# A change to a kernel

A Trainium2 kernel in raw Bass. Each change is traced through the code before it is run; then its result is given, and at the end why.

## The inputs

From the reference program:

~~~python
D_MODEL = 1024
BATCH = 1
SEQ = 512
DEPTH = 1
CHUNK = 64
EPS = 1e-6
GMLP_BLOCK = 128
GMLP_GROUPS = 4
GMLP_GROUP_DIM = 128
GMLP_WIDTH = GMLP_GROUPS * GMLP_GROUP_DIM
HG_HEADS = 8
HG_DK = 128
HG_DV = D_MODEL // HG_HEADS
HG_WIDTH = HG_HEADS * HG_DK
HG_VWIDTH = HG_HEADS * HG_DV
N_BRANCH = 2
D_FF = 4 * D_MODEL
IN_SPLITS = (GMLP_WIDTH, GMLP_WIDTH, HG_WIDTH, HG_WIDTH, HG_VWIDTH, HG_VWIDTH, D_MODEL, D_MODEL)
IN_COLS = sum(IN_SPLITS)
DEPTH_2 = 2
N_EVEN = (DEPTH_2 + 1) // 2
N_ODD = DEPTH_2 // 2
D_FF_2 = 2816
N_MOD = 9
ATT_HEADS = 4
ATT_QK_DIM = 64
ATT_V_DIM = 2 * ATT_QK_DIM
QK_COLS = ATT_HEADS * 2 * ATT_QK_DIM
ATT_WIDTH = ATT_HEADS * ATT_V_DIM
Q_BLOCK = 128
POOL_WINDOWS = (2, 4, 8, 16)
POOL_GROUPS = len(POOL_WINDOWS)
POOL_WIDTH = D_MODEL // 2
POOL_GROUP_DIM = POOL_WIDTH // POOL_GROUPS
AB_IN_WIDTH = 2 * QK_COLS + ATT_WIDTH + POOL_WIDTH
MIX_WIDTH = ATT_WIDTH + POOL_WIDTH
CONV_WIDTH = D_MODEL
CONV_K = 3
_drawn_inputs = setup_inputs
def setup_inputs(seed=0):
    out = dict(first_inputs(seed))
    for name, value in second_inputs(seed + 1).items():
        if name != "x":
            out[name + "_2"] = value
    return out
def setup_inputs(seed=0):
    import zlib
    import numpy as np
    out = dict(_drawn_inputs(seed))
    spreads = {}
    factors = {'gmlp_ln_g': 2.988,
     'gmlp_ln_b': 7.623,
     'hg_norm_g': 2.676,
     'qk_norm_g_2': 8.0,
     'lambda_q1_2': 64.0,
     'lambda_k1_2': 200.0,
     'lambda_q2_2': 4.299,
     'lambda_k2_2': 2.82,
     'subln_g_2': 2.913}
    for name, (base, spread) in spreads.items():
        noise = np.random.default_rng([zlib.crc32(name.encode()), seed]).standard_normal(out[name].shape)
        drawn = base * np.exp(spread * noise) if base else spread * noise
        out[name] = __import__('jax').numpy.asarray(drawn.astype(out[name].dtype))
    for name, factor in factors.items():
        out[name] = (out[name] * factor).astype(out[name].dtype)
    return out
~~~

## The kernel

This version passes the check below. Parts that the changes do not touch are left out, as marked.

~~~python
from contextlib import ExitStack
import concourse.bass as bass
from concourse import mybir
F32 = mybir.dt.float32
F32R = mybir.dt.float32r
I32 = mybir.dt.int32
U8 = mybir.dt.uint8
ALU = mybir.AluOpType
ACT = mybir.ActivationFunctionType
AX = mybir.AxisListType
ds = bass.ds
P = 128
EPS = 1e-6
class Steps:
    def __init__(self, sem, names, reps=1, base=0):
        self.sem, self.names, self.base, self.per = sem, list(names), base, len(names)
        assert len(set(self.names)) == self.per
        self.end = base + reps * self.per
        self.place = {n: k for k, n in enumerate(self.names)}
        self.cursor = 0
    def one(self, name):
        assert self.names[self.cursor % self.per] == name, (name, self.names[self.cursor % self.per])
        self.cursor += 1
        return 1
    def after(self, name, i=0):
        k = self.base + self.place[name] + 1
        return k + i * self.per if isinstance(i, int) else i * self.per + k
    def before(self, i=0):
        return self.base + i * self.per if isinstance(i, int) else i * self.per + self.base
# ... lines 30 to 37 left out
):
    _, S, D = x.shape
    DK = D // P
    NT = S // P
    PAN = 2 * P
# ... lines 43 to 48 left out
    QUADS = DK // 2
    HALVES = [64, 32, 16, 8, 4, 2, 1]
    LV = len(HALVES)
    MODS = w_ada_2.shape[2] // P
# ... lines 53 to 84 left out
    with ctx:
# ... lines 86 to 94 left out
        def sem(name):
            return ctx.enter_context(nc.semaphore(name))
# ... lines 97 to 113 left out
        ident = sb("ident", [P, P], F32)
        causal = sb("causal", [P, P], F32)
        cols = sb("cols", [P, 112], F32)
        mod = sb("mod", [P, 2, MODS], F32)
        b_cols = sb("b_cols", [P, 2, MODS], F32)
# ... lines 119 to 140 left out
        x_in = ar("x_in", [P, NT, D], F32, 0)
        vec_rows = ar("vec_rows", [P, P], F32, 16)
        b_rows = ar("b_rows", [MODS, 2, P], F32, 17)
# ... lines 144 to 147 left out
        sq_mix = ar("sq_mix", [P, 2, QUADS, S], F32, 32)
# ... lines 149 to 157 left out
        def level_scores(v):
            if v == LV:
                return pm[:, 0:2, :].rearrange("p b (t n) -> p (b t) n", n=P)
            return pm[:, (v + 2) % 4, :].rearrange("p (t n) -> p t n", n=P // 2)
        def per_head(buf):
            return buf[:, :, :].rearrange("p a n -> p (a n)")[:, 0:2 * 768].rearrange("p (h n) -> p h n", h=2)
        eq = per_head(de)
        sc = per_head(ql)
        kd = nt[:, :, 0:384]
        plain_ssq, plain_rstd = ev[:, 1, 0:S], ev[:, 1, S:2 * S]
        gm_in = nt
        gu = ar("gu", [P, GW // P, S], F32, 48)
        gv = ar("gv", [P, NT, GW], F32, 56)
        gy = ar("gy", [P, GW // P, S], F32, 64)
        ws_t = ar("ws_t", [P, 4, P], F32, 72)
        bn = ar("bn", [P, NT, 6], F32, 74)
        mv = ar("mv", [P, NT, 2], F32, 75)
        ada_in = ar("ada_in", [P, 2, AQ], F32, 0)
        ada_acc = ar("ada_acc", [P, AQ], F32, 18)
        ada_tr = ar("ada_tr", [P, AQ], F32, 27)
        ada_red = ar("ada_red", [P, AQ // 32], F32, 36)
        quarter_cols = ar("quarter_cols", [P, 4, P], F32, 80)
        qk = ar("qk", [P, 8, S], F32, 0)
        vv = ar("vv", [P, NT, S], F32, 16)
        pu = ar("pu", [P, 4, S], F32, 24)
        pr = ar("pr", [P, 2, 2, S], F32, 32)
        wt = ar("wt", [P, 2, S], F32, 40)
        pool_m = ar("pool_m", [P, 4, P], F32, 44)
        lam_in = ar("lam_in", [P, 4, 64], F32, 46)
        lam_pr = ar("lam_pr", [P, 64], F32, 47)
        cv = ar("cv", [P, 2, S + 2], F32, 0)
        cy = ar("cy", [P, 2, S], F32, 6)
        po = ctx.enter_context(nc.psum_tensor("po", [P, 2, 2, S], F32))
        pm = ctx.enter_context(nc.psum_tensor("pm", [P, 4, S], F32))
        raw_landed = [sem("raw_landed0"), sem("raw_landed1")]
        hi_done = sem("weight_hi_act")
# ... lines 194 to 200 stand in the diff
        masks_ready = sem("masks_ready")
        ada_landed = [sem("ada_landed0"), sem("ada_landed1")]
        gm_landed = sem("gm_landed")
        at_landed = sem("at_landed")
        query_landed = [sem("query_landed0"), sem("query_landed1")]
        stored = [sem("stored0"), sem("stored1")]
        s_pre_pe, s_pre_dve, s_pre_act = sem("pre_pe"), sem("pre_dve"), sem("pre_act")
        s_pre_pool = sem("pre_pool")
        s_n_act, s_n_dve, s_n_pe = sem("norm_act"), sem("norm_dve"), sem("norm_pe")
        s_fin_dve = sem("final_norm_dve")
        s_tail_pe, s_tail_dve = sem("tail_half_pe"), sem("tail_half_dve")
        s_r_act, s_r_dve = sem("gates_act"), sem("gates_dve")
        s_h_act, s_h_dve, s_h_pe = sem("hg_act"), sem("hg_dve"), sem("hg_pe")
        s_g_act, s_g_dve, s_g_pe = sem("gm_act"), sem("gm_dve"), sem("gm_pe")
        s_m_act, s_m_dve = sem("mix_act"), sem("mix_dve")
        s_f_act, s_f_dve, s_ada = sem("ff_act"), sem("ff_dve"), sem("ada_dve")
        s_asum, s_mod_pe, s_mod = sem("ada_sums"), sem("modulation_pe"), sem("modulation_dve")
        s_mods = sem("mods")
        s_win = sem("windows_pool")
        s_w_act, s_w_dve = sem("ffn_act"), sem("ffn_dve")
# ... lines 221 to 230 stand in the diff
        rows = [nt[:, 0, :], nt[:, 1, :], ev[:, 0, 0:S], ev[:, 0, S:2 * S], ev[:, 1, 0:S], ev[:, 1, S:2 * S],
                hid[:, 0:S], hid[:, S:2 * S]]
        TAIL = ["ffn", "01", "02", "10", "11", "12"]
        H = [slice(0, S // 2), slice(S // 2, S)]
        tail_pe, tail_dve = Steps(s_tail_pe, TAIL), Steps(s_tail_dve, TAIL)
        norm_act, norm_dve, norm_pe = {}, {}, {}
# ... lines 237 to 243 stand in the diff
                ba = norm_act[name].end
                names = [f"t{k}{half}" for half in "ab" for k in range(DK)] + [f"lo{k}" for k in range(DK)]
                norm_dve[name] = Steps(s_n_dve, names, base=bd)
                bd = norm_dve[name].end
                norm_pe[name] = Steps(s_n_pe, ["suma", "sumb"], base=bp)
                bp = norm_pe[name].end
                continue
            if name in TAIL:
                names = [f"sq{k}" for k in range(DK - 1)] + ["sq7a", "lna", "rstda", "hi0a", "hi1a", "sq7b"]
                names += ["hi2a", "hi3a", "lnb", "hi4a", "rstdb", "hi5a", "hi6a", "hi7a"]
                names += [f"hi{k}b" for k in range(DK)]
                norm_act[name] = Steps(s_n_act, names, base=ba)
                ba = norm_act[name].end
                names = [f"add{k}" for k in range(DK - 1)] + [f"t{k}{half}" for half in "ab" for k in range(DK)]
                names += [f"lo{k}" for k in range(DK)]
                norm_dve[name] = Steps(s_n_dve, names, base=bd)
                bd = norm_dve[name].end
                norm_pe[name] = Steps(s_n_pe, ["suma", "sumb"], base=bp)
                bp = norm_pe[name].end
                continue
            names = [f"sq{k}" for k in range(DK)] + ["ln", "rstd"] + [f"hi{k}" for k in range(DK)]
            names += ["plain_ln", "plain_rstd"] if name == "00" else []
            norm_act[name] = Steps(s_n_act, names, base=ba)
            ba = norm_act[name].end
            names = [f"add{k}" for k in range(DK - 2)] + ["t0"]
            for k in range(1, DK):
                names += [f"t{k}", f"lo{k - 1}"]
            names += [f"lo{DK - 1}"]
            norm_dve[name] = Steps(s_n_dve, names, base=bd)
            bd = norm_dve[name].end
            norm_pe[name] = Steps(s_n_pe, ["sum"] + (["plain_sum"] if name == "00" else []), base=bp)
            bp = norm_pe[name].end
        fin_dve = Steps(s_fin_dve, ["sqg", "sqe", "sum6", "sum7"] + [f"p{k}" for k in range(DK)]
                        + [f"x{k}" for k in range(DK)])
        fr_act = Steps(s_r_act, ["e", "l", "eq", "lq", "rq", "k", "qc", "E0"], reps=PAIRS)
        fr_dve = Steps(s_r_dve, ["a", "lf", "t"] + [f"cum{j}" for j in range(2 * NT)]
# ... lines 280 to 352 left out
                    "rs30", "p30", "w30", "y2", "mx32", "rs31", "p31", "w31", "mx33", "rs32", "p32", "w32", "yl2",
                    "rs33", "p33", "w33"]
        names_p += ["ss3"]
        names_a += ["sqo3", "lno3", "rso3", "yh3"]
        names_d += ["y3", "yl3"]
        names = []
        for g, w in enumerate(WIN):
            for m in range(w.bit_length() - 1):
                names += [f"pa{g}{m}", f"pb{g}{m}"]
            names += [f"pd{g}", f"pm{g}", f"pf{g}"]
        win_pool = Steps(s_win, names)
        at_act, at_dve, at_pe = Steps(s_a_act, names_a), Steps(s_a_dve, names_d), Steps(s_a_pe, names_p)
        cv_act = Steps(s_c_act, ["hi"], reps=PAIRS)
        cv_dve = Steps(s_c_dve, ["z"] + [f"{n}{it}{b}" for it in range(PAIRS) for n in ("y0", "y1", "y2", "lo")
                                         for b in range(2) if not (n == "lo" and b)])
        out_pe = Steps(s_o_pe, ["t0", "t1", "t2", "h0", "t3a", "t3b"])
        out_dve = Steps(s_o_dve, ["e0", "e1", "x6", "e2", "x7a", "x7b", "e3b"])
        C_MIX, C_FFN, C_FINAL, C_NG, C_CONV, C_PS, C_C, C_SUB, C_HG, C_QG = 0, 8, 16, 24, 72, 96, 100, 108, 109, 110
        def norm_cols(name):
            plain = {"mix": C_MIX, "ffn": C_FFN}
            if name in plain:
                return cols[:, plain[name]:plain[name] + DK], zero8[:, :]
            if name == "00":
                return pair_gain[:, :], mod[:, 0, 0:DK]
            l, j = int(name[0]), int(name[1])
            return mgain[:, 3 * l + j, :], mod[:, l, 3 * j * DK:(3 * j + 1) * DK]
        AHEAD = [8, 12, 17, 22, 27, 32, 37, 42, 51, 55, 59]
        x_unit = {"ffn": U_OUT, "00": U_FF + 8 * FFG - 4,
                  "01": U_FFN[0, 0, len(GROUPS) - 1] + GROUPS[-1], "02": U_ABO,
                  "10": U_FFN[0, 1, len(GROUPS) - 1] + GROUPS[-1],
                  "11": U_FFN[1, 0, len(GROUPS) - 1] + GROUPS[-1], "12": U_CO}
        def taken(eng, un, banks=2):
            s = un % 2
            eng.wait_ge(out_taken[s], un - s + 2 + banks)
        def wait_x(eng, name, k):
            taken(eng, x_unit[name] + k // 2, k % 2 + 1)
# ... lines 389 to 398 stand in the diff
                kc = src.shape[1]
                dst = w_raw[:, slot, 0:kc * PAN].rearrange("p (k n) -> p k n", k=kc)
                sp.dma_start(dst, src).then_inc(raw_landed[slot], 16)
            def view(w):
                return w.rearrange("(k p) n -> p k n", p=P)
            win = view(w_in[0])
            for h, landed in enumerate((first_landed, raw_landed[0])):
                c = slice(h * DK // 2, (h + 1) * DK // 2)
                sp.dma_start(w_raw[:, 0, h * UNIT // 2:(h + 1) * UNIT // 2].rearrange("p (k n) -> p k n", k=DK // 2),
                             win[:, c, ZF:ZF + PAN]).then_inc(landed, 16)
            for k, o in enumerate((ZQ, ZO, ZI)):
                load((k + 1) % 2, 2 * k if k else None, win[:, :, o:o + PAN])
            with sp.Fori(1, PAIRS) as i:
                for k, o in enumerate((ZF, ZQ, ZO, ZI)):
                    load(k % 2, at(i, 8, 2 * (U_HG + k) - 2), win[:, :, ds(i * PAN + o, PAN)])
            for k, o in enumerate((ZU, ZU + PAN, ZV, ZV + PAN)):
                load(k % 2, 2 * (U_GM + k) - 2, win[:, :, o:o + PAN])
            wua, wub = view(w_up_a[0]), view(w_up_b[0])
            with sp.Fori(1, PAIRS + 1) as i:
                for k, (w, o) in enumerate(((win, GB), (wub, 0), (win, GA), (wua, 0))):
                    load(k % 2, at(i, 8, 2 * (U_MIX + k - 4) - 2), w[:, :, ds(i * PAN + (o - PAN), PAN)])
            def square(w, u0, n=4):
                v = view(w)
                with sp.Fori(0, n // 2) as i:
                    for k in range(2):
                        load(k, at(i, 4, 2 * (u0 + k) - 2), v[:, :, ds(i * 2 * PAN + k * PAN, PAN)])
            square(w_out[0], U_OUT)
            wf1 = view(w_ff1[0])
            wf2 = w_ff2[0].rearrange("(g k p) n -> g p k n", p=P, k=DK)
            with sp.Fori(0, FFG) as g:
                for k in range(4):
                    load(k % 2, at(g, 16, 2 * (U_FF + k) - 2), wf1[:, :, ds(g * D + k * PAN, PAN)])
                for k in range(4):
                    load(k % 2, at(g, 16, 2 * (U_FF + 4 + k) - 2),
                         wf2[ds(g, 1), :, :, k * PAN:(k + 1) * PAN].rearrange("g p k n -> p (g k) n"))
            def ffn(l, j):
                vg, vu = view(ffn_wg_2[l, j]), view(ffn_wu_2[l, j])
                r0 = 0
                for g, n in enumerate(GROUPS):
                    u0 = U_FFN[l, j, g]
                    with sp.Fori(0, n // 2) as i:
                        load(0, at(i, 4, 2 * u0 - 2), vg[:, :, ds(i * PAN + r0, PAN)])
                        load(1, at(i, 4, 2 * u0), vu[:, :, ds(i * PAN + r0, PAN)])
                    square(ffn_wd_2[l, j, r0:r0 + n * P, :], u0 + n)
# ... lines 443 to 446 left out
            def load_heads(slot, un, h):
                sp.wait_ge(lo_done, 2 * un - 2)
                dst = w_raw[:, slot, :].rearrange("p (k two n) -> p k two n", k=DK, two=2)
                sp.dma_start(dst[:, :, 0, :], wqk[:, :, 0, h * P:(h + 1) * P]).then_inc(query_landed[slot], 16)
                sp.dma_start(dst[:, :, 1, :], wqk[:, :, 1, h * P:(h + 1) * P]).then_inc(raw_landed[slot], 16)
# ... lines 452 to 459 left out
            square(w_out_ab_2[0], U_ABO)
# ... lines 461 to 463 left out
            with sp.Fori(1, PAIRS // 2 + 1) as i:
# ... lines 465 to 467 left out
            square(w_out_c_2[0], U_CO)
            ffn(1, 1)
            for v in range(3):
                sp.wait_ge(s_o_dve, out_dve.after(f"e{v}"))
                sp.dma_start(out[0, :, v * PAN:(v + 1) * PAN].rearrange("(t p) d -> p t d", p=P),
                             ev[:, v % 2, :].rearrange("p (t d) -> p t d", t=NT)).then_inc(stored[v % 2], 16)
            sp.wait_ge(s_o_dve, out_dve.after("e3b"))
            sp.dma_start(out[0, S // 2:S, 3 * PAN:4 * PAN].rearrange("(t p) d -> p t d", p=P),
                         ev[:, 1, S:2 * S].rearrange("p (t d) -> p t d", t=NT // 2)).then_inc(stored[1], 16)
            sp.wait_ge(stored[0], 3 * 16)
            sp.wait_ge(stored[1], 2 * 16)
        @block.gpsimd
        def _(pool):
            pool.memset(ones[:, :], 1.0).then_inc(consts_ready, 1)
            pool.memset(half_ones[:, :], 0.0).then_inc(consts_ready, 1)
            pool.memset(ident[:, :], 0.0).then_inc(consts_ready, 1)
            pool.memset(causal[:, :], 0.0).then_inc(consts_ready, 1)
            pool.wait_ge(consts_ready, 4)
            pool.affine_select(out=ident[:, :], in_=ident[:, :], compare_op=ALU.not_equal, fill=1.0, base=0,
# ... lines 487 to 500 left out
            for h, half in enumerate("ab"):
# ... lines 502 to 516 left out
            for g, w in enumerate(WIN):
                src = pu[:, g, :]
                sh = 1
                for m in range(w.bit_length() - 1):
                    dst = hid[:, (m % 2) * S:(m % 2 + 1) * S]
# ... lines 522 to 525 left out
                    pool.tensor_tensor(dst[:, sh:S], src[:, sh:S], src[:, 0:S - sh], ALU.add)\
                        .then_inc(s_win, win_pool.one(f"pa{g}{m}"))
                    pool.tensor_copy(dst[:, 0:sh], src[:, 0:sh]).then_inc(s_win, win_pool.one(f"pb{g}{m}"))
                    src, sh = dst, sh * 2
# ... lines 530 to 538 left out
        def _(pe):
# ... lines 540 to 625 left out
            def first_products(un, name):
                pe.wait_ge(out_taken[0], un + 2)
                for half, cols_ in zip("ab", H):
# ... lines 629 to 652 left out
                low_rows(range(3))
                pe.wait_ge(out_taken[1], un + 2)
                if name == "mix":
                    for j in range(2, QUADS):
                        pe.wait_ge(s_pre_dve, pre_dve.after(f"x{j}b"))
                for k in range(DK):
                    if k in (0, DK // 2):
                        pe.wait_ge(hi_done, 2 * un + 3 + (k > 0))
                    for b in range(2):
                        c = slice(k * PAN + b * P, k * PAN + (b + 1) * P)
                        pe.matmul(po[:, 1, b, :], w_hi[:, 1, c], a_hi[:, k, :], start=(k == 0), stop=False)
                low_rows(range(3, DK))
                for b in range(2):
                    for k in range(DK):
                        c = slice(k * PAN + b * P, k * PAN + (b + 1) * P)
                        pe.matmul(po[:, 1, b, :], w_hi[:, 1, c], a_lo[:, k, :], start=False, stop=False)
                pe.wait_ge(lo_done, 2 * un + 4)
                for b in range(2):
                    for k in range(DK):
                        c = slice(k * PAN + b * P, k * PAN + (b + 1) * P)
                        mm = pe.matmul(po[:, 1, b, :], w_lo[:, 1, c], a_hi[:, k, :], start=False, stop=(k == DK - 1))
                    mm.then_inc(chunk_done, 1)
            def norm_sum(name):
                pe.wait_ge(norm_dve[name].sem, norm_dve[name].after(f"add{DK - 3}"))
                pe.matmul(pm[:, 0, :], ones[:, :], ssq[:, :], start=True, stop=False)
                for k in (DK - 2, DK - 1):
                    pe.wait_ge(s_n_act, norm_act[name].after(f"sq{k}"))
                    gains = sum_gain[:, k - (DK - 2), :] if name == "00" else ones[:, :]
                    mm = pe.matmul(pm[:, 0, :], gains, sq[:, k % 2, :], start=False, stop=(k == DK - 1))
                mm.then_inc(s_n_pe, norm_pe[name].one("sum"))
                if name == "00":
                    pe.wait_ge(s_fin_dve, fin_dve.after(f"p{DK - 1}"))
                    pe.matmul(pm[:, 1, :], ones[:, :], plain_ssq, start=True, stop=True)\
                        .then_inc(s_n_pe, norm_pe[name].one("plain_sum"))
            def normed(name):
                return lambda k: pe.wait_ge(norm_dve[name].sem, norm_dve[name].after(f"lo{k}"))
# ... lines 689 to 701 stand in the diff
                    for b in range(2):
# ... lines 703 to 725 stand in the diff
                    pe.wait_ge(lo_done, at(un, 2, 2))
                    pe.wait_ge(out_taken[slot], at(un, 1, 2 - slot))
                if tokens:
                    o = po[:, slot, :, :].rearrange("p b (t n) -> p (b t) n", n=PAN)
                    t = j // 4
                    for k in range(2 * (j % 4), 2 * (j % 4) + 2):
                        ah, al = a_hi[:, k, t * P:(t + 1) * P], a_lo[:, k, t * P:(t + 1) * P]
                        wh, wl = w_hi[:, slot, k * PAN:(k + 1) * PAN], w_lo[:, slot, k * PAN:(k + 1) * PAN]
                        pe.matmul(o[:, t, :], ah, wh, start=(k == 0), stop=False)
                        pe.matmul(o[:, t, :], ah, wl, start=False, stop=False)
                        mm = pe.matmul(o[:, t, :], al, wh, start=False, stop=(k == DK - 1))
                else:
                    b, k = divmod(j, DK)
                    wh = w_hi[:, slot, k * PAN + b * P:k * PAN + (b + 1) * P]
                    wl = w_lo[:, slot, k * PAN + b * P:k * PAN + (b + 1) * P]
                    o = po[:, slot, b, :]
                    pe.matmul(o, wh, a_hi[:, k, :], start=(k == 0), stop=False)
                    pe.matmul(o, wh, a_lo[:, k, :], start=False, stop=False)
                    mm = pe.matmul(o, wl, a_hi[:, k, :], start=False, stop=(k == DK - 1))
                if j % 8 == 7:
                    mm.then_inc(chunk_done, 1)
# ... lines 747 to 752 stand in the diff
                u0 = p * 4 + (U_HG + 4)
                def ahead(j0, j1):
                    for j in range(j0, j1):
                        m = j // 16
                        sixteenth(m % 2, u0 + m, m in tokens, j % 16)
                ahead(0, AHEAD[0])
                for n, v in enumerate([LV] + list(range(LV))):
                    if v == LV:
                        pe.wait_ge(s_h_dve, hg_dve.before(p))
                        pe.wait_ge(s_r_act, fr_act.after("qc", p))
                    else:
                        pe.wait_ge(s_h_dve, hg_dve.after(f"K{v}", p))
                        if v >= 2:
                            pe.wait_ge(s_h_dve, hg_dve.after(f"cp{LV if v < 4 else v - 4}", p))
                    out_v = level_scores(v)
                    for t in range(2 * NT):
                        if v == LV:
                            ks, qs = kk[:, t * P:(t + 1) * P], qq[:, t * P:(t + 1) * P]
                        else:
                            ks, qs = kl[:, v % 2, t * P:(t + 1) * P], ql[:, v % 2, t * P // 2:(t + 1) * P // 2]
                        mm = pe.matmul(out_v[:, t, :], ks, qs, start=True, stop=True)
                    mm.then_inc(s_h_pe, hg_pe.one(f"s{v}"))
                    ahead(AHEAD[n], AHEAD[n + 1])
                pe.wait_ge(s_h_dve, hg_dve.after("KD", p))
                for h in range(2):
                    for j in range(NT - 1):
                        n = (NT - 1 - j) * P
                        o = (0, 384, 640)[j]
                        dst = pm[:, 2 * h + (j > 0), (0, 0, 256)[j]:(0, 0, 256)[j] + n]
                        mm = pe.matmul(dst, kd[:, h, j * P:(j + 1) * P], eq[:, h, o:o + n], start=True, stop=True)
                    mm.then_inc(s_h_pe, hg_pe.one(f"x{h}"))
                ahead(AHEAD[LV + 1], AHEAD[LV + 2])
                pe.wait_ge(s_h_act, hg_act.after("sc1", p))
                pe.wait_ge(out_taken[1], p * 4 + (U_HG + 6))
                for h in range(2):
                    for i in range(NT):
                        dst = pm[:, h, i * P:(i + 1) * P]
                        mm = pe.matmul(dst, zi[:, i, h * P:(h + 1) * P], st[:, h * NT + i, :],
                                       start=True, stop=(i == 0))
                        for j in range(i):
                            o = (0, 384, 640)[j] + (i - 1 - j) * P
                            mm = pe.matmul(dst, zi[:, j, h * P:(h + 1) * P], sc[:, h, o:o + P],
# ... lines 795 to 808 left out
            for g in range(4):
                mm = pe.transpose(pm[:, 0, g * P:(g + 1) * P], gm_in[:, 0, g * P:(g + 1) * P], ident[:, :])
# ... lines 811 to 861 left out
            def chunk_turned(c, tokens):
                for t in tokens:
                    o = (t % 2) * PAN + (c % 2) * P
                    mm = pe.transpose(pm[:, 2 * (c // 2 % 2) + t // 2, o:o + P], xT[:, c, t * P:(t + 1) * P], ident[:, :])
                return mm
            def last_down(u0, kc, wait_k):
                def turned(v):
                    taken(pe, u0 + v)
                    if v == 2:
                        pe.wait_ge(s_o_dve, out_dve.after("e0"))
                    chunk_turned(2 * v, range(NT))
                    chunk_turned(2 * v + 1, range(NT)).then_inc(s_o_pe, out_pe.one(f"t{v}"))
                product(0, u0, kc, b_hi, b_lo, wait_k)
                product(1, u0 + 1, kc, b_hi, b_lo)
                turned(0)
                product(0, u0 + 2, kc, b_hi, b_lo)
                turned(1)
# ... lines 879 to 881 left out
                for b, cols_ in ((0, slice(0, S)), (1, H[0]), (1, H[1])):
# ... lines 883 to 897 left out
                    if b == 0:
                        turned(2)
                for h, half in enumerate("ab"):
# ... lines 901 to 1034 left out
            def transposes(k):
# ... lines 1036 to 1039 left out
                for j in range(i + 1):
                    mm = pe.transpose(po[:, 1, 0, j * P:(j + 1) * P], pr[:, k % 2, 0, j * P:(j + 1) * P], ident[:, :])
# ... lines 1042 to 1137 left out
        def _(act):
# ... lines 1139 to 1150 left out
            def norm_halves(name, u0):
# ... lines 1152 to 1154 left out
                def square(k, cols_, step):
                    act.activation(sq[:, k % 2, cols_], xT[:, k, cols_], ACT.Square).then_inc(s_n_act, na.one(step))
                def log(half):
                    act.wait_ge(s_n_pe, norm_pe[name].after(f"sum{half}"))
                    c = H["ab".index(half)]
                    act.activation(rstd[:, c], pm[:, "ab".index(half), c], ACT.Ln, bias=eps_col[:, :], scale=1.0 / D)\
                        .then_inc(s_n_act, na.one(f"ln{half}"))
                def root(half):
                    act.wait_ge(s_n_act, na.after(f"ln{half}"))
                    c = H["ab".index(half)]
                    act.activation(rstd[:, c], rstd[:, c], ACT.Exp, scale=-0.5).then_inc(s_n_act, na.one(f"rstd{half}"))
                def hi(k, half):
                    act.wait_ge(nd.sem, nd.after(f"t{k}{half}"))
                    c = H["ab".index(half)]
                    act.activation(a_hi[:, k, c], rows[k][:, c], ACT.Identity, bias=shift[:, k:k + 1])\
                        .then_inc(s_n_act, na.one(f"hi{k}{half}"))
                for k in range(DK - 1):
# ... lines 1172 to 1176 left out
                    square(k, slice(0, S), f"sq{k}")
                act.wait_ge(s_tail_dve, tail_dve.after(name))
                act.wait_ge(nd.sem, nd.after(f"add{DK - 3}"))
                square(DK - 1, H[0], "sq7a")
# ... lines 1181 to 1185 left out
                square(DK - 1, H[1], "sq7b")
# ... lines 1187 to 1239 left out
                (100, c_2.rearrange("a (k p) -> (a k) p", p=P)),
                (108, subln_g_2),
                (109, hg_norm_g),
            ]
            for at_row, src in vectors:
                act.dma_start(vec_rows[at_row:at_row + src.shape[0], :], src).then_inc(vec_landed, 16)
            for h in range(2):
                act.dma_start(vec_rows[110:112, 64 * h:64 * h + 64], qk_norm_g_2[0]).then_inc(vec_landed, 16)
            act.dma_start(b_rows[:, :, :], b_ada_2.rearrange("l (k p) -> k l p", p=P)).then_inc(vec_landed, 16)
            log_exp_table()
            def first_norm():
                na, nd = norm_act["mix"], norm_dve["mix"]
                def square(j, half):
                    act.wait_ge(s_pre_dve, pre_dve.after(f"x{j}{half}"))
                    h = "ab".index(half)
                    act.activation(sq_mix[:, h, j, :].rearrange("p (b n) -> p b n", b=2),
                                   xT[:, 2 * j:2 * j + 2, H[h]], ACT.Square).then_inc(s_n_act, na.one(f"sq{j}{half}"))
                def log(half):
                    act.wait_ge(s_n_pe, norm_pe["mix"].after(f"sum{half}"))
                    c = H["ab".index(half)]
                    act.activation(rstd[:, c], pm[:, "ab".index(half), c], ACT.Ln, bias=eps_col[:, :], scale=1.0 / D)\
                        .then_inc(s_n_act, na.one(f"ln{half}"))
                def root(half):
                    act.wait_ge(s_n_act, na.after(f"ln{half}"))
                    c = H["ab".index(half)]
                    act.activation(rstd[:, c], rstd[:, c], ACT.Exp, scale=-0.5).then_inc(s_n_act, na.one(f"rstd{half}"))
                def hi(k, half):
                    act.wait_ge(nd.sem, nd.after(f"t{k}{half}"))
                    c = H["ab".index(half)]
                    act.activation(a_hi[:, k, c], rows[k][:, c], ACT.Copy).then_inc(s_n_act, na.one(f"hi{k}{half}"))
                def first_weight_hi(h):
                    act.wait_ge((first_landed, raw_landed[0])[h], 16)
                    part = slice(h * UNIT // 2, (h + 1) * UNIT // 2)
                    act.activation(w_hi[:, 0, part], w_raw[:, 0, part], ACT.Copy).then_inc(hi_done, 1)
                for j in range(QUADS):
                    square(j, "a")
# ... lines 1276 to 1284 stand in the diff
                first_weight_hi(1)
                hi(2, "a")
                hi(3, "a")
                log("b")
                hi(4, "a")
                root("b")
                for k in range(5, DK):
                    hi(k, "a")
                for k in range(DK):
                    hi(k, "b")
                weight_hi(1, s=1)
            first_norm()
            act.wait_ge(s_pre_dve, pre_dve.after("vec"))
            act.activation(c_act[:, :], cols[:, C_C:C_C + DK], ACT.Exp, scale=-1.0)\
                .then_inc(s_pre_act, pre_act.one("ec"))
            def flat(buf):
                return buf.rearrange("p b n -> p (b n)")
            def evac(m, p):
                s = m % 2
                done(p * 4 + (U_HG + m))
                if m == 3:
                    act.activation(zi[:, :, :], po[:, s, :, :].rearrange("p b (t n) -> p (b t) n", n=PAN), ACT.Copy)\
                        .then_inc(out_taken[s], 2)
                else:
                    act.activation((ev[:, 0, :], flat(sq[:, :, :]), zo[:, :])[m], flat(po[:, s, :, :]), ACT.Copy)\
                        .then_inc(out_taken[s], 2)
            def gate_step(p, step):
                if step == "e":
                    act.wait_ge(s_r_dve, fr_dve.after("a", p))
                    act.activation(ev[:, 1, :], ev[:, 1, :], ACT.Exp).then_inc(s_r_act, fr_act.one("e"))
                elif step == "l":
                    act.wait_ge(s_r_act, fr_act.after("e", p))
                    act.activation(hid[:, :], ev[:, 1, :], ACT.Ln, bias=one_col[:, :])\
                        .then_inc(s_r_act, fr_act.one("l"))
                elif step == "eq":
                    done(p * 4 + (U_HG + 1))
                    act.activation(flat(sq[:, :, :]), flat(po[:, 1, :, :]), ACT.Exp, scale=-1.0)\
# ... lines 1322 to 1364 left out
            def pair(p, more):
# ... lines 1366 to 1394 left out
                for h in range(2):
                    for j in range(NT - 1):
                        for i in range(j + 1, NT):
                            o = (0, 384, 640)[j] + (i - 1 - j) * P
                            src = cum[:, h * S + i * P:h * S + (i + 1) * P]
                            dst = eq[:, h, o:o + P]
                            if i == j + 1:
                                ins = act.activation(dst, src, ACT.Exp)
                            else:
# ... lines 1404 to 1408 left out
                                ins = act.activation(dst, src, ACT.Exp, bias=between)
# ... lines 1410 to 1527 left out
            act.activation(ident_r[:, :], ident[:, :], ACT.Copy).then_inc(s_a_act, at_act.one("ir"))
# ... lines 1529 to 1665 left out
        def _(dve):
# ... lines 1667 to 1700 left out
            def norm_halves(name, u0, rest):
                na, nd = norm_act[name], norm_dve[name]
                gain, shift = norm_cols(name)
                def t(k, half):
                    c = H["ab".index(half)]
                    dve.scalar_tensor_tensor(rows[k][:, c], xT[:, k, c], gain[:, k:k + 1], rstd[:, c],
                                             ALU.mult, ALU.mult).then_inc(nd.sem, nd.one(f"t{k}{half}"))
                dve.wait_ge(s_n_act, na.after("rstda"))
# ... lines 1709 to 1753 left out
                    def gated(b, cols_=slice(0, S), s=s, v=v):
                        c = 2 * v + b
                        got = pm[:, 2, cols_] if cols_ is H[1] else po[:, s, b, cols_]
                        if gates is None:
                            return dve.tensor_tensor(xT[:, c, cols_], got, xT[:, c, cols_], ALU.add)
                        return dve.scalar_tensor_tensor(xT[:, c, cols_], got, gates[:, c:c + 1], xT[:, c, cols_],
                                                        ALU.mult, ALU.add)
                    dve.wait_ge(chunk_done, 2 * (u0 + v) + 1)
                    gated(0).then_inc(out_taken[s], 1)
                    if v == 3 and then in TAIL:
                        dve.wait_ge(s_tail_pe, tail_pe.after(then))
                        gated(1, H[0]).then_inc(s_tail_dve, tail_dve.one(then))
                        add_squares(then, (DK - 2,))
                        def rest():
                            dve.wait_ge(chunk_done, 2 * (u0 + 3) + 2)
                            gated(1, H[1]).then_inc(out_taken[s], 1)
                        norm_halves(then, u0, rest)
                        break
                    dve.wait_ge(chunk_done, 2 * (u0 + v) + 2)
                    gated(1).then_inc(out_taken[s], 1)
                    if v < 2 or (more and (v == 2 or then is None)):
                        weight_lo(u0 + v + 2, s=s)
                    if beside is not None:
                        beside(v)
            for s in (s_h_dve, s_m_dve, s_f_dve, s_w_dve):
                dve.sem_inc(s, 1)
            for s in range(2):
                dve.sem_inc(out_taken[s], 2)
            dve.memset(small[:, :], 0.0).then_inc(s_pre_dve, pre_dve.one("zero"))
            def turned(j, half):
                dve.wait_ge(s_pre_pe, pre_pe.after(f"x{j}{half}"))
                src = pm[:, j, :] if half == "a" else po[:, j // 2, j % 2, :]
                dve.tensor_copy(xT[:, 2 * j:2 * j + 2, H["ab".index(half)]], src.rearrange("p (b n) -> p b n", b=2))\
                    .then_inc(s_pre_dve, pre_dve.one(f"x{j}{half}"))
            def first_norm():
                na, nd = norm_act["mix"], norm_dve["mix"]
                def t(k, half):
# ... lines 1791 to 1800 stand in the diff
                dve.wait_ge(s_pre_dve, pre_dve.after("vec"))
# ... lines 1802 to 1814 stand in the diff
                    t(k, "b")
                for k in range(DK):
                    dve.wait_ge(s_n_act, na.after(f"hi{k}b"))
                    dve.tensor_tensor(a_lo[:, k, :], rows[k], a_hi[:, k, :].bitcast(F32), ALU.subtract)\
                        .then_inc(nd.sem, nd.one(f"lo{k}"))
                weight_lo(1, s=1)
            first_norm()
            for l in range(2):
                dve.wait_ge(s_pre_pe, pre_pe.after(f"b{l}"))
                dve.tensor_copy(b_cols[:, l, :], pm[:, 3 - l, 0:MODS]).then_inc(s_pre_dve, pre_dve.one(f"b{l}"))
            dve.wait_ge(s_pre_act, pre_act.after("ec"))
            dve.tensor_scalar(c_act[:, :], c_act[:, :], 1.0, None, ALU.add).then_inc(s_pre_dve, pre_dve.one("c1"))
            dve.wait_ge(s_pre_dve, pre_dve.after("c1"))
            dve.reciprocal(c_act[:, :], c_act[:, :]).then_inc(s_pre_dve, pre_dve.one("c2"))
            dve.wait_ge(s_pre_dve, pre_dve.after("c2"))
            dve.tensor_tensor(c_act[:, :], c_act[:, :], cols[:, C_C:C_C + DK], ALU.mult)\
                .then_inc(s_pre_dve, pre_dve.one("c3"))
            def halves(buf, h):
                return buf.rearrange("p (b n) -> p b n", n=2 * h)
            dve.wait_ge(consts_ready, 15)
            dve.tensor_tensor(xor_i[:, :], xor_i[:, :], col_i[:, :], ALU.bitwise_xor).then_inc(masks_ready, 1)
            dve.tensor_scalar(gt_f[:, :], dif_i[:, :], 0.0, None, ALU.is_gt).then_inc(masks_ready, 1)
            dve.wait_ge(masks_ready, 2)
            for v in range(LV):
                h = HALVES[v]
                dve.scalar_tensor_tensor(level_mask[:, v, 0:P // 2].rearrange("p (b n) -> p b n", n=h),
                                         halves(xor_i[:, :], h)[:, :, h:2 * h], float(2 * h),
                                         halves(gt_f[:, :], h)[:, :, h:2 * h],
                                         ALU.is_lt, ALU.mult).then_inc(masks_ready, 1)
            dve.tensor_scalar(level_mask[:, LV, :], dif_i[:, :], 0.0, None, ALU.is_equal).then_inc(masks_ready, 1)
            dve.memset(kl[:, :, :], 0.0).then_inc(masks_ready, 1)
            dve.wait_ge(masks_ready, LV + 4)
            def flat(buf):
                return buf.rearrange("p b n -> p (b n)")
            def decay(p, step):
                if step == "a":
                    dve.wait_ge(out_taken[0], p * 4 + (U_HG + 4))
# ... lines 1852 to 1874 left out
            def exponents(v, semaphore, steps):
                h = HALVES[v]
                c3, d3 = halves(cum[:, :], h), halves(de[:, v % 2, :], h)
                n = 2 * S // (2 * h)
                mid = c3[:, :, h - 1:h].to_broadcast([P, n, h])
                dve.tensor_tensor(d3[:, :, h:2 * h], c3[:, :, h:2 * h], mid, ALU.subtract)\
                    .then_inc(semaphore, steps.one(f"Dr{v}"))
                dve.tensor_tensor(d3[:, :, 0:h], mid, c3[:, :, 0:h], ALU.subtract)\
                    .then_inc(semaphore, steps.one(f"Dl{v}"))
            def pair(p, more):
# ... lines 1885 to 1934 left out
                for h in range(2):
                    if h:
                        scores_there(LV - 1)
                    c3 = cum[:, h * S:h * S + 384].rearrange("p (t n) -> p t n", n=P)
                    dve.tensor_tensor(kd[:, h, :].rearrange("p (t n) -> p t n", n=P),
                                      c3[:, :, P - 1:P].to_broadcast([P, NT - 1, P]), c3, ALU.subtract)\
# ... lines 1941 to 2011 left out
            def branches(i, first=False):
                u0 = i * 4 + U_MIX
                for v in range(2):
# ... lines 2015 to 2017 left out
                    dst = hid[:, :] if v == 0 else ev[:, 1, :]
                    if v == 0:
                        dve.wait_ge(s_m_dve, mix_dve.before(i))
                    dve.tensor_tensor(dst, ev[:, v, :], po[:, 1, :, :].rearrange("p b n -> p (b n)"), ALU.mult)\
# ... lines 2022 to 2079 left out
            for r in range(4):
                for q in range(4):
                    dve.tensor_copy(quarter_cols[32 * q:32 * q + 32, r, 32 * r:32 * r + 32],
                                    ident[32 * q:32 * q + 32, 32 * q:32 * q + 32]).then_inc(masks_ready, 1)
# ... lines 2084 to 2432 left out
~~~

## The check

Each version is built for the chip and then run in the instruction-level simulator with its race detector on. The run must end, and the outputs must be finite and agree with the reference within bounds. A version can fail by a data race, a semaphore race, a deadlock, NaN or inf, wrong values, a read of memory that it has not written, or a refusal by the build. The simulator fills memory that was never written with NaN and refuses most reads of bytes that still belong to an earlier tile.

## Change 1, to the kernel above

~~~diff
--- before.py
+++ after.py
@@ -194,7 +194,7 @@
         lo_done = sem("weight_lo_dve")
         chunk_done = sem("chunk_done")
         out_taken = [sem("out_taken0"), sem("out_taken1")]
-        x_landed = [sem("x_landed0"), sem("x_landed1")]
+        x_landed = [sem(f"x_landed{t}") for t in range(NT)]
         first_landed = sem("first_landed")
         vec_landed = sem("vec_landed")
         consts_ready = sem("consts_ready")
@@ -221,10 +221,9 @@
         s_a_act, s_a_dve, s_a_pe = sem("at_act"), sem("at_dve"), sem("at_pe")
         s_c_act, s_c_dve = sem("cv_act"), sem("cv_dve")
         s_o_pe, s_o_dve, s_o_act = sem("out_pe"), sem("out_dve"), sem("out_act")
-        pre_pe = Steps(s_pre_pe, [f"x{j}a" for j in range(QUADS)] + [f"x{j}b" for j in range(QUADS - 1)]
-                       + ["vec", f"x{QUADS - 1}b", "b0", "b1"])
-        pre_dve = Steps(s_pre_dve, ["zero"] + [f"x{j}a" for j in range(QUADS)] + [f"x{j}b" for j in range(QUADS - 1)]
-                        + ["vec", f"x{QUADS - 1}b", "b0", "b1", "c1", "c2", "c3"])
+        pre_pe = Steps(s_pre_pe, [f"x{j}{half}" for half in "ab" for j in range(QUADS)] + ["vec", "b0", "b1"])
+        pre_dve = Steps(s_pre_dve, ["zero"] + [f"x{j}{half}" for half in "ab" for j in range(QUADS)]
+                        + ["vec", "b0", "b1", "c1", "c2", "c3"])
         pre_pool = Steps(s_pre_pool, [f"add{j}{half}" for half in "ab" for j in (0, 2)])
         pre_act = Steps(s_pre_act, ["ec"])
         NORMS = ["mix", "ffn", "00", "01", "02", "10", "11", "12"]
@@ -237,7 +236,7 @@
         ba = bd = bp = 0
         for name in NORMS:
             if name == "mix":
-                names = ["sq0a", "sq1a", "sq2a", "sq3a", "sq0b", "sq1b", "lna", "rstda", "sq2b", "sq3b"]
+                names = ["sq0a", "sq1a", "sq2a", "sq3a", "sq0b", "sq1b", "sq2b", "lna", "rstda", "sq3b"]
                 names += ["hi0a", "hi1a", "hi2a", "hi3a", "lnb", "hi4a", "rstdb", "hi5a", "hi6a", "hi7a"]
                 names += [f"hi{k}b" for k in range(DK)]
                 norm_act[name] = Steps(s_n_act, names, base=ba)
@@ -389,10 +388,8 @@
         block = ctx.enter_context(nc.Block())
         @block.sync
         def _(sp):
-            for h in range(2):
-                sp.dma_start(x_in[:, 2 * h:2 * h + 2, :],
-                             x[0, 2 * h * P:2 * (h + 1) * P, :].rearrange("(t p) d -> p t d", p=P))\
-                    .then_inc(x_landed[h], 16)
+            for t in range(NT):
+                sp.dma_start(x_in[:, t, :], x[0, t * P:(t + 1) * P, :]).then_inc(x_landed[t], 16)
             def load(slot, free, src):
                 if free is not None:
                     sp.wait_ge(lo_done, free)
@@ -689,13 +686,13 @@
             def normed_hi(name):
                 return lambda k: pe.wait_ge(s_n_act, norm_act[name].after(f"hi{k}"))
             pe.wait_ge(consts_ready, 15)
-            def turn(j, h):
+            def turn(j, h, t):
                 dst = pm[:, j, :] if h == 0 else po[:, j // 2, j % 2, :]
                 for b in range(2):
-                    for t in range(2):
-                        mm = pe.transpose(dst[:, (2 * b + t) * P:(2 * b + t + 1) * P],
-                                          x_in[:, 2 * h + t, (2 * j + b) * P:(2 * j + b + 1) * P], ident[:, :])
-                mm.then_inc(s_pre_pe, pre_pe.one(f"x{j}{'ab'[h]}"))
+                    mm = pe.transpose(dst[:, (2 * b + t) * P:(2 * b + t + 1) * P],
+                                      x_in[:, 2 * h + t, (2 * j + b) * P:(2 * j + b + 1) * P], ident[:, :])
+                if t:
+                    mm.then_inc(s_pre_pe, pre_pe.one(f"x{j}{'ab'[h]}"))
             def first_sum_of(h):
                 for j in (0, 2):
                     pe.wait_ge(s_pre_pool, pre_pool.after(f"add{j}{'ab'[h]}"))
@@ -703,23 +700,15 @@
                         mm = pe.matmul(pm[:, h, H[h]], ones[:, :], sq_mix[:, h, j, H[b]],
                                        start=(j == 0 and b == 0), stop=(j == 2 and b == 1))
                 mm.then_inc(s_n_pe, norm_pe["mix"].one(f"sum{'ab'[h]}"))
-            pe.wait_ge(x_landed[0], 16)
-            for j in range(QUADS):
-                turn(j, 0)
-            pe.wait_ge(x_landed[1], 16)
-            for j in range(QUADS - 1):
-                turn(j, 1)
+            for h in range(2):
+                for t in range(2):
+                    pe.wait_ge(x_landed[2 * h + t], 16)
+                    for j in range(QUADS):
+                        turn(j, h, t)
             pe.wait_ge(vec_landed, 12 * 16)
             pe.wait_ge(s_pre_dve, pre_dve.after("x2a"))
             pe.transpose(pm[:, 2, 0:112], vec_rows[0:112, :], ident[0:112, 0:112])\
                 .then_inc(s_pre_pe, pre_pe.one("vec"))
-            turn(QUADS - 1, 1)
-            pe.wait_ge(s_pre_dve, pre_dve.after("x3a"))
-            for l in range(2):
-                if l == 1:
-                    pe.wait_ge(s_pre_dve, pre_dve.after("vec"))
-                pe.transpose(pm[:, 3 - l, 0:MODS], b_rows[:, l, :], ident[0:MODS, 0:MODS])\
-                    .then_inc(s_pre_pe, pre_pe.one(f"b{l}"))
             first_sum_of(0)
             def sixteenth(slot, un, tokens, j):
                 if j == 0:
@@ -747,6 +736,9 @@
             for j in range(2):
                 pe.wait_ge(s_pre_dve, pre_dve.after(f"x{j}b"))
             first_products(U_HG, "mix")
+            for l in range(2):
+                pe.transpose(pm[:, 3 - l, 0:MODS], b_rows[:, l, :], ident[0:MODS, 0:MODS])\
+                    .then_inc(s_pre_pe, pre_pe.one(f"b{l}"))
             product(0, U_HG + 2, DK, a_hi, a_lo)
             product_tokens(1, U_HG + 3)
             def pair(p, tokens):
@@ -1276,9 +1268,9 @@
                 square(0, "b")
                 square(1, "b")
                 first_weight_hi(0)
+                square(2, "b")
                 log("a")
                 root("a")
-                square(2, "b")
                 square(3, "b")
                 hi(0, "a")
                 hi(1, "a")
@@ -1791,10 +1783,9 @@
                     c = H["ab".index(half)]
                     dve.scalar_tensor_tensor(rows[k][:, c], xT[:, k, c], cols[:, C_MIX + k:C_MIX + k + 1], rstd[:, c],
                                              ALU.mult, ALU.mult).then_inc(nd.sem, nd.one(f"t{k}{half}"))
-                for j in range(QUADS):
-                    turned(j, "a")
-                for j in range(QUADS - 1):
-                    turned(j, "b")
+                for half in "ab":
+                    for j in range(QUADS):
+                        turned(j, half)
                 dve.wait_ge(s_pre_pe, pre_pe.after("vec"))
                 dve.tensor_copy(cols[:, :], pm[:, 2, 0:112]).then_inc(s_pre_dve, pre_dve.one("vec"))
                 weight_lo(0, (0,), s=0)
@@ -1802,13 +1793,10 @@
                 dve.wait_ge(s_n_act, na.after("rstda"))
                 t(0, "a")
                 t(1, "a")
-                turned(QUADS - 1, "b")
                 t(2, "a")
                 t(3, "a")
                 weight_lo(0, (1,), s=0)
                 for k in range(4, DK):
-                    if k == DK - 2:
-                        dve.wait_ge(s_pre_dve, pre_dve.after(f"x{QUADS - 1}b"))
                     t(k, "a")
                 dve.wait_ge(s_n_act, na.after("rstdb"))
                 for k in range(DK):
~~~

### Trace

1. The hunks in order.
 - `x_landed` grows from two semaphores to `NT` = 4.
 - `pre_pe` becomes x0a..x3a, x0b..x3b, vec, b0, b1. `pre_dve` is reordered the same way behind "zero", with c1..c3 last.
 - The "mix" list of `norm_act` puts sq2b before lna.
 - SP loads `x_in` with four DMAs of one token block each.
 - `turn` takes one token block; PE loops h, t, j. The b0/b1 transposes (pm banks 3 and 2, `b_rows`) leave their place before `first_sum_of(0)`, losing the waits on "x3a" and "vec".
 - They are reissued after `first_products(U_HG, "mix")`.
 - ACT issues `square(2, "b")` before `log("a")`.
 - DVE turns all of "a", then all of "b", before "vec".
 - The late `turned(QUADS - 1, "b")` and its wait before t6a go.

2. Loads. SEQ is 512, so NT = 4. Trip t writes `x_in[:, t, :]` from rows t*128 to t*128+127, [128, 1024] on both sides, and adds 16 to its own semaphore. PE waits `x_landed[2 * h + t], 16`: indices 0, 1, 2, 3. One DMA per semaphore means 16 is the full count, which the Trainium skill's DMA page says is the only value meaning that all data landed. Two extra semaphores are two more of the 256 on the core, of which some are reserved. No other printed line names `x_landed`.

3. Are all quarters of a bank written before DVE reads it? For j=0, h=0: t=0 writes columns 0:128 (b=0) and 256:384 (b=1), with no increment; t=1 writes 128:256 and 384:512, and the last one increments x0a. Banks interleave 0,1,2,3 and then 0,1,2,3 again. Matmuls complete in program order by the TensorE page, so x0a covers all four. These are independent transposes and nothing accumulates, so interleaving across banks loses no partial sum. The last trip, j=3, h=1, lands in `po[:, 1, 1, :]`.
 Bank collision? DVE reads pm bank j only after x{j}a, while PE is on later banks or in po. The next PE write to bank 2 is "vec", behind the retained wait on "x2a". That closes it.

4. Do the step names agree with issue order? PE: x0a..x3a, x0b..x3b, vec, then b0, b1 after the products: matches. DVE: zero, turned a 0..3, turned b 0..3, vec, then in the later loop b0, b1, then c1, c2, c3: matches. ACT: sq0a..3a, sq0b, sq1b, (weight hi, another semaphore), sq2b, lna, rstda, sq3b, hi0a, hi1a, hi2a, hi3a, lnb, hi4a, rstdb, hi5a..: matches. The assert in `one` cannot fire here.

5. Can the new order stall? PE reaches "vec" needing only the x loads, `vec_landed` and x2a. DVE's `turned(3, "b")` needs x3b from PE, issued before "vec" with no DVE wait in front. ACT's sq2b needs DVE's x2b, also available. `log("a")` needs suma, which needs add0a and add2a; those steps are fed by the four "a" squares that ACT issues first. The pool's own waits are left out. DVE's rstda wait comes after all eight turns, so sq2b and sq3b have their inputs. hi0a and hi1a need t0a and t1a, which DVE issues right after rstda. `weight_lo(0, (1,))` follows t3a, while `first_weight_hi(1)` follows only hi1a. No circle appears.

6. The second sum: lnb needs sumb, whose call stands in left-out lines of `first_products`. Its add2b depends on sq3b, which ACT issues before any hi. Its destination is pm bank 1, columns 256:512, which b0 and b1 do not touch.

7. b0 writes pm bank 3 with no wait of its own. Is the DVE read of x3a finished? Inside `first_products`, name "mix" runs `pe.wait_ge(s_pre_dve, pre_dve.after(f"x{j}b"))` up to j=3. That value is 9, and x3a is increment 5, so the read is over. PE executes this wait before b0 in its own stream.

8. b1 writes pm bank 2, which DVE's "vec" copy reads. The removed wait named "vec" = 10, above the 9 just seen, so another edge is needed. PE also waits `lo_done, 2 * un + 4` inside `first_products`. `load((k + 1) % 2, 2 * k ...)` against the general `2 * (U_HG + k) - 2` form puts U_HG at 0, so the value is 4. The increments to 4 come from `weight_lo(0, (0,))`, `weight_lo(0, (1,))` and `weight_lo(1, s=1)`. The last two are issued after `dve.wait_ge(s_pre_dve, pre_dve.after("vec"))`. Reaching 4 therefore implies the vec copy completed. b1 follows that wait on PE: ordered.

9. Does moving b0/b1 make a circle with DVE? DVE waits b0 after `first_norm()`, whose last act is `weight_lo(1, s=1)`. PE's products need exactly that and nothing from b_cols. c1..c3 follow later. ACT's "ec" needs "vec". PE then goes on to `product(0, U_HG + 2, ...)`. No return edge shows.

10. Next writers of banks 2 and 3: `level_scores(0)` is bank 2 and waits on `hg_dve` K0; `level_scores(1)` is bank 3 and waits on K1. DVE issues these after the b copies, and `dve.wait_ge(s_pre_dve, pre_dve.after("c1"))` lies between, a count that includes b0 and b1. The order holds.

11. The removed DVE wait before t6a: t6a reads `xT[:, 6, 0:256]`, written by x3a; t6b reads the half written by x3b. The wait on "vec" (10) now sits above both. For po, `first_products` takes slot 0 behind the retained waits on x0b and x1b, and slot 1 behind x2b and x3b.

12. `b_rows` is read later than before. Its landing is covered by `vec_landed, 12 * 16` earlier on PE. Who overwrites arena offset 17? `ada_in` starts at 0, and `ada_acc` at 18 suggests that it reaches over 17. The issue point and guard of the ada loads are left out. Were that guard tied to an early product count instead of to b1, the move would expose it; a guard by step name follows the move. No printed line shows a failure. `x_in`'s other printed readers finish earlier on PE.

13. Weighing: counts, step lists, banks and engine order agree. The riskiest access is the b1 transpose into pm bank 2 without its "vec" wait, closed by `pe.wait_ge(lo_done, 2 * un + 4)` behind DVE's wait on "vec". The residue is the unseen guard on `ada_in` over `b_rows`, a possible data race only. The forecast is a pass.

Verdict before the run: it passes the check (chance of passing: 86 in 100).

### Result

The version passed the check.

## Why change 1 passed

A near version failed with a data race:

~~~text
PsumBankConflict: PSUM bank conflict (core 0): PE WRITE(pm) and the earlier DVE READ(pm) both use PSUM bank 6, partitions 0-31, and nothing orders them: the earlier instruction is DVE instruction #4 and engine PE is only synchronized with DVE instructions through #0.
Prior Instruction I-12490 : DVE TensorCopy wait:S[pre_pe]>=3 out=[dt.float32@xT_49_set+2048:[[4096, 128], [512, 2], [1, 256]]] in=[dt.float32@pm_set+1024:[[2048, 128], [1, 512]]]  update:S[pre_dve]++1
[cut]
~~~

From that version to this one:

~~~diff
--- before.py
+++ after.py
@@ -707,4 +707,5 @@
                         turn(j, h, t)
             pe.wait_ge(vec_landed, 12 * 16)
+            pe.wait_ge(s_pre_dve, pre_dve.after("x2a"))
             pe.transpose(pm[:, 2, 0:112], vec_rows[0:112, :], ident[0:112, 0:112])\
                 .then_inc(s_pre_pe, pre_pe.one("vec"))
~~~

The place that could most easily have broken is the "vec" transpose, which rewrites `pm[:, 2, 0:112]` after DVE's `turned(2, "a")` has read bank 2. PE's turns into po need no DVE progress, so PE could otherwise arrive while that copy is pending. The line that holds is `pe.wait_ge(s_pre_dve, pre_dve.after("x2a"))`, which waits for value 4.

The near version lacks exactly that line. The message's DVE TensorCopy waits `pre_pe>=3`, which is x2a, reads `pm_set+1024` (element 1024, the third 512-element bank of pm) and writes xT from element 2048, chunk 4. It calls this physical bank 6, behind po's four banks, with PE synchronized only through DVE instruction #0. The message prints no PE instruction, but the differing line makes the "vec" transpose the likely writer. `vec_landed` orders only DMAs. The rule is the message's, and the PSUM page agrees: engines sharing a bank and quadrant need a semaphore.

The same wait stands in the passing kernel. The moved b0 and b1 are covered by other edges: `first_products` waits through x3b (9), and its `lo_done` wait for 4 needs `weight_lo` calls that DVE issues after its wait on "vec".

The trace in hindsight. The forecast was right. Step 3 decided the pair that the near version's message concerns, naming "the retained wait on "x2a"", although step 13 ranked b1 as riskier; step 8 closed b1.

Step 5 is false in "needing only the x loads, `vec_landed` and x2a": PE also passes `pe.wait_ge(consts_ready, 15)` first. Step 9 is false in "need exactly that": `first_products` also waits on `hi_done` and `out_taken`.

Step 6 rested on left-out lines for the sumb call, step 8 for what each `weight_lo` adds to `lo_done`, and step 12 for the `ada_in` guard. The pass settles step 12's doubt in the simulator: no race over `b_rows` was reported. The chip was not run.

To carry over. When transposes are regrouped and a PSUM bank is reused for another purpose, find the wait that puts the last VectorE read of that bank before the new TensorE write; here the DMA wait in front of the write, on `vec_landed`, does not order it.
